# A change to a kernel

A Trainium2 kernel in raw Bass. Each change is traced through the code before it is run; then its result is given, and at the end why.

## The inputs

From the reference program:

~~~python
D_MODEL = 1024
BATCH = 1
SEQ = 1024
DEPTH = 1
GRID_W = 64
CTX_LEN = 256
D_MIX = D_MODEL
D_MLSTM = D_MIX // 2
D_CONV = D_MIX - D_MLSTM
M_HEADS = 4
V_DIM = D_MLSTM // M_HEADS
QK_DIM = V_DIM // 2
D_QK = M_HEADS * QK_DIM
N_GATES = 4 * M_HEADS
CHUNK = 128
CONV_WIDTH = 31
N_EXPERTS = 64
TOP_K = 8
D_EXPERT = D_MODEL // 4
D_SHARED = D_EXPERT
ROUTE_SCALE = 2.5
EXPERT_BLOCK = 128
EPS = 1e-6
IN_SPLITS = (D_QK, 2 * D_QK, 2 * D_QK + D_MLSTM, 2 * D_QK + 2 * D_MLSTM,
             2 * D_QK + 2 * D_MLSTM + N_GATES, 2 * D_QK + 2 * D_MLSTM + N_GATES + D_CONV)
D_IN = 2 * D_QK + 2 * D_MLSTM + N_GATES + 2 * D_CONV
CHUNK_2 = 64
LEFT_CHUNKS = 8
BAND = LEFT_CHUNKS + 1
ATTN_HEADS = 8
HEAD_DIM = 64
D_ATTN = ATTN_HEADS * HEAD_DIM
MAX_REL = 256
REL_FUTURE = CHUNK_2 - 1
N_REL = REL_FUTURE + MAX_REL + 1
D_SSM = D_MODEL // 2
SSM_GROUP = 16
SSM_GROUPS = D_SSM // SSM_GROUP
SSM_STATE = 64
STEP_MIN = 0.001
STEP_MAX = 0.1
N_BRANCH = 2
N_GROUPS = 4
TOP_K_2 = 2
def setup_inputs(seed=0):
    out = dict(first_inputs(seed))
    for name, value in second_inputs(seed + 1).items():
        if name != "x":
            out[name + "_2"] = value
    return out
def setup_inputs(seed=0):
    import zlib
    import numpy as np
    out = dict(_drawn_inputs(seed))
    spreads = {}
    factors = {'conv_ln_b': 2.819,
     'mix_norm_gain_2': 3.657,
     'b_gate_2': 8.0,
     'q_gain_2': 8.0,
     'k_gain_2': 5.985,
     'rel_bias_2': 5.44,
     'ssm_lambda_re_2': 64.0,
     'ssm_log_step_2': 18.887,
     'ssm_b_re_2': 31.728,
     'ssm_b_im_2': 24.624,
     'ssm_c_re_2': 28.848,
     'ssm_c_im_2': 24.952,
     'b_glu_2': 23.275,
     'group_bias_2': 46.705,
     'expert_bias_2': 33.413,
     'ssm_lambda_im_2': 6.289,
     'ffn_norm_gain_2': 4.721}
    for name, (base, spread) in spreads.items():
        noise = np.random.default_rng([zlib.crc32(name.encode()), seed]).standard_normal(out[name].shape)
        drawn = base * np.exp(spread * noise) if base else spread * noise
        out[name] = jnp.asarray(drawn.astype(out[name].dtype))
    for name, factor in factors.items():
        out[name] = (out[name] * factor).astype(out[name].dtype)
    return out
~~~

## The kernel

This version passes the check below. Parts that the changes do not touch are left out, as marked.

~~~python
import math
from contextlib import ExitStack
import concourse.bass as bass
from concourse import mybir
F32 = mybir.dt.float32
F32R = mybir.dt.float32r
I32 = mybir.dt.int32
ACT = mybir.ActivationFunctionType
ALU = mybir.AluOpType
AX_X = mybir.AxisListType.X
P = 128
D = 1024
KD = D // P
# ... lines 14 to 37 left out
        self.sem, self.n = nc.alloc_semaphore(name), 0
# ... lines 39 to 43 left out
    def link(self, eng, ins):
        self.then(ins)
        self.wait(eng)
# ... lines 47 to 50 left out
    s.nc, s.A, s.out = nc, A, out
    sb = lambda name, shape, dt=F32: nc.alloc_sbuf_tensor(name, shape, dt)
    s.psum = nc.alloc_psum_tensor("psum", [P, 8 * 512], F32)
    s.bank = [s.psum[:, i * 512:(i + 1) * 512] for i in range(8)]
    s.ident = sb("ident", [P, P])
# ... lines 56 to 72 left out
    s.act_c = Chain(nc, "act_own")
# ... lines 74 to 80 left out
def sem(s, name):
    s.sems.append(s.nc.alloc_semaphore(name))
    return s.sems[-1]
# ... lines 84 to 87 left out
def here(s):
    return -(-s.nc.sbuf_base // 32) * 32
# ... lines 90 to 95 left out
        sb = lambda n: s.mixer.enter_context(s.nc.sbuf_tensor(n, [P, self.ALL], F32))
        self.ss, self.rs = sb("norm_ss"), sb("norm_rs")
        self.landed = [sem(s, f"norm_landed{i}") for i in range(self.ALL)]
# ... lines 99 to 121 left out
    def inverse(self, dve, part):
        c, half = self.s.dve_c, self.part(part).stop // 2
        dve.wait_ge(self.summed_a, half)
        dve.wait_ge(self.summed_v, half)
        ss = self.columns(self.ss, part)
        c.link(dve, dve.tensor_scalar(ss, ss, 1.0 / D, EPS, ALU.mult, ALU.add))
        dve.reciprocal(ss, ss).then_inc(self.inverted, 1)
    def root(self, act, part):
        act.wait_ge(self.inverted, part + 1)
        act.activation(self.columns(self.rs, part), self.columns(self.ss, part), ACT.Sqrt).then_inc(self.rooted, 1)
# ... lines 132 to 136 left out
        act.activation(self.tile(i), self.tile(i), ACT.Copy, scale=self.rs[:, i:i + 1]).then_inc(self.scaled_a, 1)
# ... lines 138 to 142 left out
        to = s.hcT[:, k, :] if g == 0 else s.hT[:, k, (g - 1) * n:g * n]
# ... lines 144 to 183 left out
    nc, A = s.nc, s.A
# ... lines 185 to 303 left out
        self.s, self.at, self.slots, self.products, self.part, self.gain_row = s, at, slots, products, part, gain_row
        self.product_ready, self.added = sem(s, "ada_product_ready"), sem(s, "ada_added")
        self.ada_in = [sem(s, f"ada_in{i}") for i in range(2)]
        self.rows_in, self.gain_in = sem(s, "ada_rows_in"), [sem(s, f"ada_gain_in{i}") for i in range(2)]
        self.ada_used, self.finished = sem(s, "ada_used"), sem(s, "ada_finished")
    def load(self, pool):
        A, s = self.s.A, self.s
        src = A["w_ada"][0].rearrange("(h k p) n -> h p k n", p=P, h=2)
        for h in range(2):
            c0 = (2 + 3 * h) * D
            pool.dma_start(s.gpost[:, h, :], A["b_ada"][0:1, c0:c0 + D].to_broadcast([P, D])).then_inc(self.rows_in, 16)
        n_gain = 0
        for q in range(2 * self.TILES):
            j, kh = divmod(q, 2)
            if q >= 2:
                self.add(pool, q - 2)
                pool.wait_ge(self.ada_used, q - 1)
            c0 = 2 * D + j * 512
            pool.dma_start(self.slots[q % 2], src[kh][:, :, c0:c0 + 512]).then_inc(self.ada_in[q % 2], 16)
            if kh == 0 and (2 + j // 2) % 3 == 2:
                if n_gain >= 2:
                    pool.wait_ge(self.finished, n_gain - 1)
                name = ("g_post_mix", "g_post_ffn")[n_gain // 2]
                pool.dma_start(self.gain_row[:, j % 2, :], A[name][0:1, (j % 2) * 512:(j % 2) * 512 + 512].to_broadcast([P, 512])).then_inc(self.gain_in[j % 2], 16)
                n_gain += 1
        for q in range(2 * self.TILES - 2, 2 * self.TILES):
            self.add(pool, q)
# ... lines 331 to 342 left out
    def add(self, pool, q):
        j, kh = divmod(q, 2)
        to = self.part[:, j % 2, :]
        if kh == 0 and j >= 2:
            pool.wait_ge(self.tile_done, self.at[j - 2] + 1)
        for k in range(self.KH):
            n = self.KH * q + k
            pool.wait_ge(self.product_ready, n + 1)
            if kh == 0 and k == 0:
                pool.tensor_copy(to, self.products[:, n % 2, :]).then_inc(self.added, 1)
            else:
                pool.wait_ge(self.added, n)
                pool.tensor_tensor(to, to, self.products[:, n % 2, :], ALU.add).then_inc(self.added, 1)
# ... lines 356 to 365 left out
        section, half = 2 + j // 2, j % 2
# ... lines 367 to 392 left out
def stage_project(s):
    nc, A = s.nc, s.A
    plan = project_plan()
    by_act = ("kt", "gb")
    place = []
# ... lines 398 to 400 left out
        place.append(count[kind in by_act])
    first = {kind: min(i for i, p in enumerate(plan) if p[0] == kind) for kind in ("qk", "v", "kt", "gt", "o", "ga", "gb")}
    last_of = {kind: max(i for i, p in enumerate(plan) if p[0] == kind) for kind in ("qk", "v", "kt", "gt", "o", "ga", "gb")}
    gated = [i for i, entry in enumerate(plan) if entry[0] == "ga"]
    with nc.sbuf_tensor("b_gt", [P, 2, N_GT], F32) as b_gt:
        weights, ring, w_ready = s.mixer_weights, s.mixer_weights.ring, s.mixer_weights.ready
# ... lines 407 to 413 left out
        with nc.Block() as block, nc.sbuf_tensor("w_gt", [P, KD, N_GT], F32) as w_gt, \
                nc.sbuf_tensor("ada_part", [P, 2, 512], F32) as part, \
                nc.sbuf_tensor("ada_gain", [P, 2, 512], F32) as gain_row:
# ... lines 417 to 591 left out
        for to, g0 in ((V["LI"], 0), (V["FG"], H1)):
# ... lines 593 to 605 left out
        c.link(act, act.activation(AB, AB, ACT.Exp, scale=-1.0))
        act.activation(AB, AB, ACT.Ln, bias=1.0).then_inc(self.logs_ready, 1)
# ... lines 608 to 666 left out
        self.ring = s.nc.alloc_sbuf_tensor_at("w_ring", [P, 2, KD, 512], F32, offset=self.AT)
        self.w_in = s.A["w_in"][0].rearrange("(k p) n -> p k n", p=P)
        self.ready = {k: sem(s, f"w_{k}_in") for k in ("qk", "v", "gt", "o", "gab0", "gab1")}
    def load(self, sp, slot, c0, name, to=0, n=512):
        for k in range(0, KD, 4):
            sp.dma_start(self.ring[:, slot, k:k + 4, to:to + n], self.w_in[:, k:k + 4, c0:c0 + n]).then_inc(self.ready[name], 16)
# ... lines 673 to 686 left out
    sb = lambda name, shape: s.mixer.enter_context(nc.sbuf_tensor(name, shape, F32))
# ... lines 688 to 702 left out
    pairs = [(j, d, k) for j in range(STEPS) for d in range(2) for k in range(H1 // 2)]
# ... lines 704 to 713 left out
    halves = [(n, m) for n in range(2) for m in range(KC)]
# ... lines 715 to 717 left out
        sb = lambda n, shape: stack.enter_context(nc.sbuf_tensor(n, shape, F32))
# ... lines 719 to 722 left out
        NM_high, NM_low = (sb(f"NM_{n}", [NCOL, P]) for n in ("high", "low"))
        NM4 = [sb(f"NM4_{n}", [NCOL, H1, P]) for n in ("high", "low")]
# ... lines 725 to 943 left out
def stage_mix(s):
# ... lines 945 to 947 left out
    half = lambda u, k: s.bank[4 + 2 * (u % 2) + k // 2][:, (k % 2) * 2 * P:(k % 2 + 1) * 2 * P]
    to_hT = lambda u, k: s.hT[:, k, u * 2 * P:(u + 1) * 2 * P]
    gain = lambda k: s.vec[:, VEC["norm_g"] + k:VEC["norm_g"] + k + 1]
    with nc.Block() as block:
# ... lines 952 to 983 left out
        def _(act):
            act.wait_ge(h_inv, 1)
            act.activation(s.hs[:, :], s.hs[:, :], ACT.Sqrt).then_inc(h_root, 1)
            for u in range(NU):
                for i in (2 * u, 2 * u + 1):
                    n, m = divmod(i, KC)
                    g, b = VEC["conv_ln_g"] + m, VEC["conv_ln_b"] + m
                    s.act_c.then(act.activation(s.hT[:, KD // 2 + m, n * N:(n + 1) * N], s.y[:, m, n * N:(n + 1) * N], ACT.Silu,
                                                scale=s.vec[:, g:g + 1], bias=s.vec[:, b:b + 1]))
# ... lines 993 to 995 left out
class OutNorm:
    LAG = 2
    def __init__(self, s, name, stack, src_T, src_low, w_src, x_src, gain, shift, rows_to, keep, router, src_high=None, post=None, bias_src=None, y=None):
# ... lines 999 to 1002 left out
        sb = lambda n, shape, dt=F32: stack.enter_context(nc.sbuf_tensor(f"{name}_{n}", shape, dt))
        with nc.sbuf_tensor(f"{name}_w_low", [P, KD, D], F32) as self.w_low:
            pass
        self.w, self.w_high = sb("w", [P, KD, D]), sb("w_high", [P, KD, D])
# ... lines 1007 to 1010 left out
        self.gain_row = sb("gain", [P, D])
# ... lines 1012 to 1015 left out
        new = lambda x: sem(s, f"{name}_{x}")
        self.w_in = [new(f"w_in{i}") for i in range(KD // 2)]
        self.b_in, self.x_in, self.w_cut, self.w_ready, self.src_cut = (new(x) for x in ("b_in", "x_in", "w_cut", "w_ready", "src_cut"))
        self.src_ready = new("src_ready")
        self.spread, self.gain_set, self.shift_set = (new(x) for x in ("spread", "gain_set", "shift_set"))
        self.done, self.moved, self.y_summed, self.y_inverted, self.y_rooted, self.y_scaled = (
            new(x) for x in ("done", "moved", "y_summed", "y_inverted", "y_rooted", "y_scaled"))
        self.added = [new(f"added_{x}") for x in ("v", "p")]
        self.x_summed, self.x_inverted, self.x_rooted, self.scaled = (new(x) for x in ("x_summed", "x_inverted", "x_rooted", "scaled"))
# ... lines 1025 to 1035 left out
    split = staticmethod(lambda x: x.rearrange("p (q k) -> p k q", k=KD))
# ... lines 1037 to 1072 left out
    def products(self, pe, i, ks):
        R = self.R
        t, n = divmod(i, 2)
        to = self.s.bank[i % 4]
        rows, cols = slice(t * P, (t + 1) * P), slice(n * 512, (n + 1) * 512)
# ... lines 1078 to 1082 left out
    def turn(self, pe, t):
        s = self.s
        if self.router.raw:
            self.wait_x(pe, t)
            rows = s.x[:, t, :]
        else:
            self.wait_normed(pe, t)
            rows = self.y[:, t % self.SLOTS, :]
# ... lines 1091 to 1105 left out
    def tensor(self, pe):
# ... lines 1107 to 1119 left out
        def half(i):
# ... lines 1121 to 1154 left out
    def scalar(self, act):
# ... lines 1156 to 1177 left out
        def root(sums, inverted, rooted, t):
            act.wait_ge(inverted, t + 1)
            act.activation(sums[:, t:t + 1], sums[:, t:t + 1], ACT.Sqrt).then_inc(rooted, 1)
        def sum_x(t):
            self.wait_x(act, t)
            if self.post is not None:
                act.wait_ge(self.y_summed, t + 1)
            elif t >= 1:
                act.wait_ge(self.x_summed, t)
            act.activation(self.sq[:, :], s.x[:, t, :], ACT.Square, accum_out=self.sums[:, t:t + 1]).then_inc(self.x_summed, 1)
# ... lines 1188 to 1234 left out
    def add(self, eng, t):
        if t < 2:
            eng.wait_ge(self.x_in, 16 * NT)
        eng.wait_ge(self.y_scaled, t + 1)
        x = self.s.x[:, t, :]
        eng.tensor_tensor(x, x, self.y[:, t % self.SLOTS, :], ALU.add).then_inc(self.added[t % 2], 1)
# ... lines 1241 to 1246 left out
    def take(self, dve, t):
        s = self.s
        for i in (2 * t, 2 * t + 1):
            dve.wait_ge(self.done, i + 1)
            if i % 2 == 0 and t >= self.SLOTS and self.post is not None:
                dve.wait_ge(self.turned, 2 * (t - self.SLOTS + 1))
                dve.wait_ge(self.stored[t % self.SLOTS], 16 * (t // self.SLOTS))
            cols = slice((i % 2) * 512, (i % 2) * 512 + 512)
            other = self.b[:, cols] if self.post is not None else s.x[:, t, cols]
            to = self.y[:, t % self.SLOTS, cols] if self.post is not None else s.x[:, t, cols]
            dve.tensor_tensor(to, s.bank[i % 4], other, ALU.add).then_inc(self.moved, 1)
    def inverse(self, dve, sums, summed, inverted, t):
        one = sums[:, t:t + 1]
        dve.wait_ge(summed, t + 1)
        self.s.dve_c.link(dve, dve.tensor_scalar(one, one, 1.0 / D, EPS, ALU.mult, ALU.add))
        dve.reciprocal(one, one).then_inc(inverted, 1)
# ... lines 1263 to 1340 left out
class Moe:
    def __init__(self, s, name, E, K, F, direct, acc=None, second=None):
# ... lines 1343 to 1345 left out
        self.rows = nc.dram_tensor(f"{name}_rows", (T, D), F32, kind="Internal").ap()
        self.acc = nc.dram_tensor(f"{name}_acc", (T, D), F32, kind="Internal").ap() if acc is None else acc
        self.accs = [self.acc] if second is None else [self.acc, second]
# ... lines 1349 to 1353 left out
        self.follow, self.first_rows = None, None
# ... lines 1355 to 1358 left out
        self.raw_at = -(-s.nc.sbuf_base // 32) * 32
        self.raw = []
# ... lines 1361 to 1364 left out
        self.low = nc.alloc_sbuf_tensor_at(f"{name}_low", [P, self.RAW * 6144], F32, offset=self.raw_at)
        self.high = nc.alloc_sbuf_tensor_at(f"{name}_high", [P, self.HIGH * 4096], F32, offset=s.x_at)
        self.high_down = nc.alloc_sbuf_tensor_at(f"{name}_high_down", [P, self.RAW * 2048], F32, offset=s.x_at + self.HIGH * 4096 * 4)
        self.w_high, self.w_low = sem(s, f"{name}_w_high"), sem(s, f"{name}_w_low")
# ... lines 1369 to 1374 left out
    LANDING_AT = 221120
# ... lines 1376 to 1381 left out
    def cut_high(self, act, e, r, ep):
        act.wait_ge(self.gu_in[r], 32 * (ep + 1))
        for part in (self.GATE, self.UP):
            at = (r % 2) * 4096 + part.start
            act.activation(self.high[:, at:at + 2048].bitcast(F32R), self.raw[r][:, part], ACT.Copy).then_inc(self.w_high, 1)
        act.wait_ge(self.dn_in[r], 16 * (ep + 1))
        act.activation(self.high_down[:, r * 2048:(r + 1) * 2048].bitcast(F32R), self.raw[r][:, self.DOWN], ACT.Copy).then_inc(self.w_high, 1)
    def cut_low(self, dve, e, r, i):
        part = (self.GATE, self.UP, self.DOWN)[i]
        at = r * 6144 + part.start
        hi = self.high_down[:, r * 2048:(r + 1) * 2048] if i == 2 else self.high[:, (r % 2) * 4096 + part.start:(r % 2) * 4096 + part.stop]
        dve.wait_ge(self.w_high, 3 * e + i + 1)
        dve.tensor_tensor(self.low[:, at:at + 2048].bitcast(F32R), self.raw[r][:, part], hi, ALU.subtract).then_inc(self.w_low, 1)
    def add_slot(self, s, r):
        self.raw.append(self.buffers.enter_context(s.nc.sbuf_tensor(f"{self.name}_raw{r}", [P, 6144], F32)))
    def load_gate_up(self, sp, e, r):
        for part, src in zip((self.GATE, self.UP), self.sources):
            sp.dma_start(self.raw[r][:, part], src[bass.ds(e, 1), :, :].rearrange("o (p k) f -> p (o k f)", p=P)).then_inc(self.gu_in[r], 16)
    def load_down(self, sp, e, r):
        sp.dma_start(self.raw[r][:, self.DOWN].rearrange("p (k d) -> p k d", d=D),
                     self.sources[2][bass.ds(e, 1), :, :].rearrange("o (k p) d -> p (o k) d", p=P)).then_inc(self.dn_in[r], 16)
    def load(self, sp, e, r):
        self.load_gate_up(sp, e, r)
# ... lines 1405 to 1416 stand in the diff
    def load_x(self, sp):
        for t in range(self.TILES):
            sp.dma_start(self.s.x[:, t, :], self.x_src[t * P:(t + 1) * P, :]).then_inc(self.x_landed, 16)
    def wait(self, sp):
        for h in range(2):
            sp.wait_ge(self.landed[h], 16)
        sp.wait_ge(self.x_landed, 16 * self.TILES)
class Router1:
    HALF = NT // 2
    raw = False
# ... lines 1427 to 1429 left out
        self.s, self.mo, E = s, mo, mo.E
# ... lines 1431 to 1434 left out
    def hold(self, stack):
        E = self.mo.E
        sb = lambda n, shape: stack.enter_context(self.s.nc.sbuf_tensor(n, shape, F32))
# ... lines 1438 to 1441 left out
    def load(self, sp):
        A = self.s.A
        sp.dma_start(self.w[:, :, :], A["w_router"][0].rearrange("(p k) e -> p k e", p=P)).then_inc(self.w_in, 16)
        sp.dma_start(self.b[:, :], A["b_router"][0:1, :].to_broadcast([P, self.mo.E])).then_inc(self.w_in, 16)
# ... lines 1446 to 1503 left out
def stage_dispatch(s, mo, gate, mask, start, idx, row_w, side=None):
# ... lines 1505 to 1511 left out
    with ExitStack() as stack:
        sb = lambda n, shape, dt=F32: stack.enter_context(nc.sbuf_tensor(f"{name}_{n}", shape, dt))
        key, blocks, before = sb("key", [P, NT, E]), sb("blocks", [P, E]), sb("before", [P, NT + 1, E])
# ... lines 1515 to 1517 left out
        place, of_block = sb("place", [P, R]), sb("of_block", [P, R])
        weight, weight_high, weight_low = sb("weight", [P, R]), sb("weight_high", [P, R]), sb("weight_low", [P, R])
        found, value = sb("found", [P, R, E]), sb("value", [P, R, 3, NB])
        here, in_block = sb("here", [P, R, P]), sb("in_block", [P, R, NB])
# ... lines 1522 to 1564 left out
                def add(q):
                    pe.wait_ge(direct_ready, q + 1)
                    for j in range(R):
                        last = pe.matmul(lists, F(here[:, j, :]), F(value[:, j, :, :].rearrange("p c b -> p (c b)")),
                                         start=(q == 0 and j == 0), stop=(q == CHUNKS - 1 and j == R - 1 and not TL))
                    last.then_inc(direct_used, 1)
# ... lines 1571 to 1697 left out
def stage_experts(s, mo, start, idx, row_w):
# ... lines 1699 to 1702 left out
    with ExitStack() as stack:
        sb = lambda n, shape, dt=F32: stack.enter_context(nc.sbuf_tensor(f"{name}_{n}", shape, dt))
        for r in range(2, mo.RAW):
# ... lines 1706 to 1716 stand in the diff
        gu_done, silu_ready, hid_ready, hid_turned = (sem(s, f"{name}_{x}") for x in ("gu_done", "silu_ready", "hid_ready", "hid_turned"))
        hh_ready, hl_ready, down_done, y_ready = (sem(s, f"{name}_{x}") for x in ("hh_ready", "hl_ready", "down_done", "y_ready"))
# ... lines 1719 to 1728 left out
        def experts(eng, one):
            with eng.Fori(0, E // 4 - 1) as ep:
                end = None
                for b in range(4):
                    end = one(4 * ep + b, b, ep, False, end)
            end = None
            for b in range(4):
                end = one(E - 4 + b, b, E // 4 - 1, b == 3, end)
        with nc.Block() as block:
            @block.sync
            def _(sp):
# ... lines 1740 to 1746 left out
                        sp.wait_ge(down_done, after + 1 + HEAD)
                        mo.load_down(sp, 4 * ep + b, b)
# ... lines 1749 to 1759 stand in the diff
                    pool.wait_ge(gathered[q], 16 * n)
                    pool.sem_inc(rows_in, 1)
                def free_y(q, n):
                    pool.wait_ge(added[q], 16 * n)
                    pool.sem_inc(y_free, 1)
                def scatter(c, q, ready, n):
                    pool.tensor_copy(is_now[q][:, :], idx[:, bass.ds(c, 1)]).then_inc(is_set, 1)
                    pool.wait_ge(is_set, c + 1)
                    pool.wait_ge(y_ready, ready)
                    if len(mo.accs) == 1:
                        pool.wait_ge(added[1 - q], 16 * n)
# ... lines 1771 to 1784 left out
                end = first_block(pool, E)
                pairs = end >> 1
# ... lines 1787 to 1861 left out
            def _(act):
                def take(g, i):
                    act.wait_ge(turned, 2 * g + i + 1)
                    act.activation(R(xg_high[:, 4 * i:4 * i + 4, :]), bx[i].rearrange("p (k n) -> p k n", k=4), ACT.Copy).then_inc(xh_ready, 1)
# ... lines 1866 to 1889 left out
                take(0, 1)
                act.activation(y_blk[:, :].rearrange("p (a n) -> p a n", n=P), s.ones[:, :].rearrange("p (o n) -> p o n", o=1).to_broadcast([P, 2 * D // P, P]),
                               ACT.Copy, scale=0.0).then_inc(y_zero, 1)
                act.wait_ge(banks_zero, 2)
                act.wait_ge(y_zero, 1)
                experts(act, expert)
# ... lines 1896 to 1902 stand in the diff
                    dve.wait_ge(xh_ready, 2 * g + i + 1)
                    k = slice(4 * i, 4 * i + 4)
                    dve.tensor_tensor(R(xg_low[:, k, :]), bx[i].rearrange("p (k n) -> p k n", k=4), xg_high[:, k, :], ALU.subtract).then_inc(xl_ready, 1)
                def place(g):
                    dve.wait_ge(rows_in, g + 1)
                    dve.wait_ge(turned, 2 * g)
                    dve.tensor_copy(xg[:, :], landing[:, bass.ds((g & 1) * D, D)]).then_inc(moved, 1)
                def take_hidden(g):
                    dve.wait_ge(hh_ready, g + 1)
                    dve.tensor_tensor(R(hid_low[:, :, :]), bh[:, 0:F].rearrange("p (k n) -> p k n", k=KF), hid_high[:, :, :], ALU.subtract).then_inc(hl_ready, 1)
# ... lines 1913 to 1930 left out
                dve.tensor_copy(xg[:, :], landing[:, 0:D]).then_inc(moved, 1)
                dve.memset(bh, 0.0).then_inc(banks_zero, 1)
                take(0, 0)
                take(0, 1)
                dve.memset(both_y, 0.0).then_inc(banks_zero, 1)
# ... lines 1936 to 1941 stand in the diff
    HALF = NT
    EARLY = HALF + 2
    def __init__(self, s, mo):
        self.s, self.mo = s, mo
# ... lines 1946 to 1949 left out
        self.stored = [sem(s, f"sh_stored{i}") for i in range(self.Y)]
# ... lines 1951 to 1955 left out
        A = self.s.A
# ... lines 1957 to 1971 left out
        for slot in range(self.Y):
# ... lines 1973 to 2009 left out
    def place(self, i):
        t, n = divmod(i, 2)
        return self.y[:, t % self.Y, n * 512:(n + 1) * 512], self.s.bank[6 + i % 2]
    def move_act(self, act, i):
        to, bank = self.place(i)
# ... lines 2015 to 2018 left out
        to, bank = self.place(i)
# ... lines 2020 to 2023 left out
    nc, A = s.nc, s.A
    mo = Moe(s, "moe1", E1, TOP1, F1, 4, second=s.second_sum)
    gain, shift = (lambda k: s.mod[:, 3, k, 0:1]), (lambda k: s.mod[:, 2, k, 0:1])
    x_kept = nc.dram_tensor("x1_kept", (T, D), F32, kind="Internal").ap()
    mo.follow = s.first_weights = FirstWeights(s, x_kept)
    router = Router1(s, mo)
    mo.first_rows = router.shared
# ... lines 2031 to 2053 left out
GG = GRP // 2
# ... lines 2055 to 2060 left out
class RelativeBias:
# ... lines 2062 to 2065 left out
        self.at = here(s)
# ... lines 2067 to 2069 left out
    def load(self, sp):
        sp.dma_start(self.row[:, self.LO:self.LO + N_REL], self.s.A["rel_bias_2"][0]).then_inc(self.rel_in, 16)
# ... lines 2072 to 2090 left out
class SsmParameters:
# ... lines 2092 to 2094 left out
        sb = lambda name, shape: stack.enter_context(s.nc.sbuf_tensor(name, shape, F32))
# ... lines 2096 to 2121 left out
    def add(self, dve, o, a, b):
        self.s.dve_c.link(dve, dve.tensor_tensor(o, a, b, ALU.add))
# ... lines 2124 to 2161 left out
    def load(self, sp):
        A = self.s.A
        sp.dma_start(self.lam[:, 0, :], A["ssm_lambda_re_2"][0].rearrange("(g two) p -> g (two p)", two=2)).then_inc(self.ins, 16)
        sp.dma_start(self.lam[:, 1, :], A["ssm_lambda_im_2"][0].rearrange("(g two) p -> g (two p)", two=2)).then_inc(self.ins, 16)
        sp.dma_start(self.step2[:, :], A["ssm_log_step_2"][0].rearrange("(g two) -> g two", two=2)).then_inc(self.ins, 16)
        for r, n in enumerate(("ssm_b_re_2", "ssm_b_im_2")):
            sp.dma_start(self.B[:, r, :, :], A[n][0].rearrange("(g two) p c -> (two p) g c", two=2)).then_inc(self.b_in, 16)
        for r, n in enumerate(("ssm_c_re_2", "ssm_c_im_2")):
            src = A[n][0].rearrange("(g two) c p -> g c two p", two=2)
            for g in range(GG):
                q = (g % 8) * SG
                sp.dma_start(self.X[q:q + SG, 2 * r + g // 8, :].rearrange("c (two p) -> c two p", two=2), src[g]).then_inc(self.c_in, 16)
# ... lines 2174 to 2266 left out
class BlockEntry:
    Y = 4
    def __init__(self, s, stack, acc, keep, qk_T, qk_at, v_tok, wide_at, ssm, bias):
        self.s, self.acc, self.keep, self.ssm, self.bias = s, acc, keep, ssm, bias
# ... lines 2271 to 2274 left out
        at = here(s)
        self.ring = stack.enter_context(nc.sbuf_tensor("w2_ring", [P, 2, KD, 512], F32))
        self.w_low = nc.alloc_sbuf_tensor_at("w2_low", [P, 2, KD, 512], F32, offset=at)
        self.ss = stack.enter_context(nc.sbuf_tensor("qk_ss", [P, 2, NT * H2], F32))
# ... lines 2279 to 2285 stand in the diff
        self.y = v_tok[:, :, :].rearrange("p t n -> p (t n)").rearrange("p (a n) -> p a n", a=self.Y)
        spare = ssm.ES.rearrange("p g n -> p (g n)")
        self.gain_row, self.y_junk, self.x_junk = spare[:, 0:D], spare[:, D:2 * D], s.gpost[:, 0, :]
        self.post = s.gpost[:, 1, :]
# ... lines 2290 to 2297 stand in the diff
        self.y_summed, self.y_inverted, self.y_rooted, self.y_scaled = (new(f"y_{x}") for x in ("summed", "inverted", "rooted", "scaled"))
        self.x_summed, self.x_inverted, self.x_rooted, self.x_normed = (new(f"x_{x}") for x in ("summed", "inverted", "rooted", "normed"))
        self.added = new("added")
        self.tile_turned, self.h_ready, self.h_low_ready = new("tile_turned"), new("h_ready"), new("h_low_ready")
        self.w_cut, self.w_ready = new("w_cut"), new("w_ready")
        self.done, self.copied_v, self.copied_a, self.squared, self.reduced = (new(x) for x in ("done", "copied_v", "copied_a", "squared", "reduced"))
# ... lines 2304 to 2311 left out
    def wait_added(self, eng, t):
        eng.wait_ge(self.added, t + 1)
    def slot(self, t):
        return self.y[:, t % self.Y, :]
    def sync(self, sp):
# ... lines 2317 to 2337 stand in the diff
            if t == 5:
                sp.wait_ge(self.joined, self.Y)
                load_weights(1)
        self.bias.load(sp)
        self.bias.store(sp)
# ... lines 2343 to 2352 left out
    def turn_tile(self, pe, t):
# ... lines 2354 to 2357 left out
        for k in range(KD):
            last = pe.transpose(s.bank[4 + 2 * (t % 2) + k // 4][:, (k % 4) * P:(k % 4 + 1) * P], self.slot(t)[:, k * P:(k + 1) * P], s.ident[:, :])
            if k % 4 == 3:
                last.then_inc(self.tile_turned, 1)
    def product(self, pe, g, t):
        s, R = self.s, self.R
        i, rows = g * NT + t, slice(t * P, (t + 1) * P)
        to = s.bank[i % 4]
# ... lines 2366 to 2373 stand in the diff
            w_high, w_low = R(self.w_high[g][:, k, :]), R(self.w_cut_low[g][:, k, :])
            pe.matmul(to, x_high, w_high, start=(k == 0), stop=False)
            pe.matmul(to, x_high, w_low, start=False, stop=False)
            last = pe.matmul(to, x_low, w_high, start=False, stop=(k == KD - 1))
        last.then_inc(self.done, 1)
    def tensor(self, pe):
# ... lines 2380 to 2390 left out
        for i in range(16):
# ... lines 2392 to 2396 left out
            for t in range(4):
                last = pe.transpose(s.bank[4 + i % 4][:, t * P:(t + 1) * P], self.toks[g][:, n * 4 + t, m * P:(m + 1) * P], s.ident[:, :])
# ... lines 2399 to 2405 stand in the diff
            self.wait_copied(pool, g * NT + t)
            if i >= 2:
# ... lines 2408 to 2411 left out
    def add(self, eng, t):
        if t >= FirstWeights.TILES:
            eng.wait_ge(self.x_in[t], 16)
        eng.wait_ge(self.y_scaled, t + 1)
        x = self.s.x[:, t, :]
# ... lines 2417 to 2424 stand in the diff
    def copy_act(self, act, i):
        act.wait_ge(self.done, i + 1)
# ... lines 2427 to 2429 left out
        act.activation(self.toks[g][:, t, :], self.s.bank[i % 4], ACT.Copy).then_inc(self.copied_a, 1)
    def scalar(self, act):
        s, R, sums = self.s, self.R, self.sums
        def sum_y(t):
            if t < self.Y:
                act.wait_ge(self.joined, t + 1)
            else:
                act.wait_ge(self.acc_all[t % self.Y], 16)
            act.wait_ge(self.y_summed, t + 1)
            act.activation(self.y_junk, self.slot(t), ACT.Square, accum_out=sums[:, 0, t:t + 1]).then_inc(self.y_summed, 1)
        def root(which, t, inverted, rooted):
            act.wait_ge(inverted, t + 1)
            one = sums[:, which, t:t + 1]
            act.activation(one, one, ACT.Sqrt).then_inc(rooted, 1)
        def sum_x(t):
            self.wait_added(act, t)
            if t >= 1:
                act.wait_ge(self.x_summed, t)
            act.activation(self.x_junk, s.x[:, t, :], ACT.Square, accum_out=sums[:, 1, t:t + 1]).then_inc(self.x_summed, 1)
            act.dma_start(self.keep[t * P:(t + 1) * P, :], s.x[:, t, :]).then_inc(self.kept[t], 16)
        def take(t):
            for h in range(2):
                act.wait_ge(self.tile_turned, 2 * t + h + 1)
# ... lines 2453 to 2466 stand in the diff
            if t < NT:
                sum_y(t)
            if t - 2 < NT:
                take(t - 2)
            if t < NT:
                root(0, t, self.y_inverted, self.y_rooted)
# ... lines 2473 to 2493 left out
        for i in range(1, 16, 2):
            g, m, n = i // 8, (i % 8) // 2, i % 2
            act.wait_ge(self.turned, i + 1)
            act.activation(self.qk_T[g][:, m, n * 512:(n + 1) * 512], s.bank[4 + i % 4], ACT.Copy,
                           scale=s.gain_q[:, :] if g == 0 else s.vec2[:, 17:18]).then_inc(self.moved_a, 1)
    def vector(self, dve):
        s, R, sums, ssm = self.s, self.R, self.sums, self.ssm
        c = s.dve_c
        def inverse(which, t, summed, inverted):
            one = sums[:, which, t:t + 1]
            dve.wait_ge(summed, t + 2 - which)
            c.link(dve, dve.tensor_scalar(one, one, 1.0 / D, EPS, ALU.mult, ALU.add))
            dve.reciprocal(one, one).then_inc(inverted, 1)
        def scale(t):
            dve.wait_ge(self.y_rooted, t + 1)
            dve.scalar_tensor_tensor(self.slot(t), self.slot(t), sums[:, 0, t:t + 1], self.post, ALU.mult, ALU.mult).then_inc(self.y_scaled, 1)
        def norm(t):
            if t == 0:
                dve.wait_ge(self.gain_in, 16)
            dve.wait_ge(self.x_rooted, t + 1)
            self.wait_added(dve, t)
            dve.scalar_tensor_tensor(self.slot(t), s.x[:, t, :], sums[:, 1, t:t + 1], self.gain_row, ALU.mult, ALU.mult).then_inc(self.x_normed, 1)
        def take(t):
            for h in range(2):
                dve.wait_ge(self.h_ready, 2 * t + h + 1)
                part = (slice(None), slice(4 * h, 4 * h + 4), slice(t * P, (t + 1) * P))
# ... lines 2520 to 2531 stand in the diff
        def copy(i):
# ... lines 2533 to 2545 left out
        def norm_heads(g):
            dve.wait_ge(self.rooted, 1)
            flat = self.toks[g].rearrange("p a b -> p (a b)").rearrange("p (a e) -> p a e", e=HD)
            r = self.ss[:, g, :].rearrange("p (a o) -> p a o", o=1).to_broadcast([P, NT * H2, HD])
            dve.tensor_tensor(flat, flat, r, ALU.mult).then_inc(self.normed, 1)
        def restore(t):
# ... lines 2552 to 2571 stand in the diff
        self.add(dve, 2)
        for t in range(3, NT + 2):
            if t < NT:
                inverse(0, t, self.y_summed, self.y_inverted)
# ... lines 2576 to 2640 left out
        self.s, self.qT, self.kT, self.v_tok, self.bias, self.yT = s, qT, kT, v_tok, bias, yT
        sb = lambda name, shape: stack.enter_context(s.nc.sbuf_tensor(name, shape, F32))
# ... lines 2643 to 2802 left out
def stage_attention(s, qT, kT, v_tok, bias, yT, ssm):
    with ExitStack() as stack:
        at = Attention(s, stack, qT, kT, v_tok, bias, yT)
# ... lines 2806 to 2819 left out
def attention2(s, yT, yT_at, ssm, acc, keep):
    nc = s.nc
    s.gain_q_set = sem(s, "gain_q_set")
    with ExitStack() as ctx:
        sb = lambda name, shape: ctx.enter_context(nc.sbuf_tensor(name, shape, F32))
# ... lines 2825 to 2827 left out
        bias = RelativeBias(s, ctx)
# ... lines 2829 to 2836 left out
def stage_ssm(s, t, yT, br):
    nc, A = s.nc, s.A
# ... lines 2839 to 2844 left out
    Y = [x.rearrange("p (t n) -> p t n", t=L2) for x in u_half]
# ... lines 2846 to 2857 left out
    half = lambda b: slice(b * GG // 2, (b + 1) * GG // 2)
# ... lines 2859 to 3154 left out
        sb = lambda name, shape: ctx.enter_context(nc.sbuf_tensor(name, shape, F32))
# ... lines 3156 to 3163 left out
        nc, A = s.nc, s.A
        self.s, self.y = s, (yaT, ysT)
        self.y_low = (nc.alloc_sbuf_tensor_at("yaT_low", [P, 4, T], F32, offset=yaT_at), s.x_cut[:, 4:8, :])
        self.at = at
        place = lambda name, shape, skip: nc.alloc_sbuf_tensor_at(name, shape, F32, offset=at + skip)
# ... lines 3169 to 3174 left out
    def load(self, sp, u):
        q, c0 = u % 2, (u % KD) * P
        sp.dma_start(self.wb[:, q], self.wb_src[:, :, c0:c0 + P]).then_inc(self.wb_in[q], 16)
        for b in range(2):
            sp.dma_start(self.w[:, q, :, b, :], self.w_src[:, :, C2_GATE + b * D + c0:C2_GATE + b * D + c0 + P]).then_inc(self.w_in[q], 16)
def stage_branches(s, br, mT):
# ... lines 3181 to 3183 left out
    with nc.sbuf_tensor("wb_room", [P, 2, KD, P], F32), nc.sbuf_tensor("wb_high", [P, 2, KD, P], F32) as wb_high, \
            nc.sbuf_tensor("h_high", [P, KD, HALF], F32) as h_high, nc.sbuf_tensor("y_high", [P, 2, 4, HALF], F32) as y_high, \
            nc.sbuf_tensor("gw_high", [P, 2, KD, 2, P], F32) as w_high, \
            nc.sbuf_tensor("branch_sig", [P, 2, 2, 512], F32) as sig, nc.sbuf_tensor("branch_tmp", [P, 2, 512], F32) as tmp:
        done, sigged, merged, h_free = (sem(s, f"n_{x}") for x in ("done", "sigged", "merged", "h_free"))
        wb_cut, wb_ready, w_cut, w_ready = (sem(s, f"n_{x}") for x in ("wb_cut", "wb_ready", "w_cut", "w_ready"))
# ... lines 3190 to 3336 left out
    def load(self, sp):
        A, w, b, NL, w_in = self.s.A, self.w, self.b, self.NL, self.w_in
        sp.dma_start(w[:, :, 0:NG2], A["w_group_router_2"][0].rearrange("(k p) e -> p k e", p=P)).then_inc(w_in, 16)
        sp.dma_start(w[:, :, NG2:NL], A["w_expert_router_2"][0].rearrange("(k p) e -> p k e", p=P)).then_inc(w_in, 16)
        sp.dma_start(b[:, 0:NG2], A["group_bias_2"].to_broadcast([P, NG2])).then_inc(w_in, 16)
        sp.dma_start(b[:, NG2:NL], A["expert_bias_2"].to_broadcast([P, E2])).then_inc(w_in, 16)
# ... lines 3343 to 3346 left out
    def place(self, t):
        return self.s.bank[7 if t in range(*self.BATCHES[7]) else 6][:, t * self.NL:(t + 1) * self.NL]
# ... lines 3349 to 3444 left out
def block2(s, acc):
    nc, A = s.nc, s.A
    x_kept = nc.dram_tensor("x2_kept", (T, D), F32, kind="Internal").ap()
    with ExitStack() as merged:
# ... lines 3449 to 3456 left out
        with nc.sbuf_tensor("mT_cut", [P, KD, T], F32) as mT_cut:
# ... lines 3458 to 3489 left out
~~~

## The check

Each version is built for the chip and then run in the instruction-level simulator with its race detector on. The run must end, and the outputs must be finite and agree with the reference within bounds. A version can fail by a data race, a semaphore race, a deadlock, NaN or inf, wrong values, a read of memory that it has not written, or a refusal by the build. The simulator fills memory that was never written with NaN and refuses most reads of bytes that still belong to an earlier tile. The race detector takes semaphore waits and drains, with what follows from them, as order. Queue order serves between TensorE's matmuls and transposes, except in the row-tile case below; on another engine it does not order a compute instruction's write after an earlier compute instruction's read, whatever the distance. It also counts as data races, when nothing orders them, two engines on one PSUM bank and 32-partition quadrant, reads included; two matmuls from different row tiles of one tiling mode into one bank and quadrant; and two Pool instructions in which different Q7 cores both read or both write the same 16 partitions, the cores being counted from each operand's start partition. A wait on an engine's compute instruction covers its earlier compute instructions. Most reads of SBUF or PSUM bytes last written under another tensor's name are refused, padding included.

## Change 1, to the kernel above

~~~diff
--- before.py
+++ after.py
@@ -1405,12 +1405,34 @@
         self.load_down(sp, e, r)
 class FirstWeights:
     TILES = NT // 2
+    SUMS = 4
+    HIGH_AT, SUMS_AT, SECOND_AT = 194816, 154880, 211200
     def __init__(self, s, x_src):
         self.s, self.x_src, self.landed, self.x_landed = s, x_src, [sem(s, f"w2_first_in{h}") for h in range(2)], sem(s, "x2_in")
-    def load(self, sp, at):
+        self.cut, self.split = sem(s, "w2_first_cut"), sem(s, "w2_first_split")
+        self.sums_in = [s.nc.alloc_semaphore(f"sums_in{t}") for t in range(self.SUMS)]
+    def place(self, at):
+        nc = self.s.nc
+        self.raw = nc.alloc_sbuf_tensor_at("w2_first", [P, KD, 512], F32, offset=at)
+        self.low = nc.alloc_sbuf_tensor_at("w2_first_low", [P, KD, 512], F32, offset=at)
+        self.high = nc.alloc_sbuf_tensor_at("w2_first_high", [P, KD, 512], F32, offset=self.HIGH_AT)
+        self.first_sums = nc.alloc_sbuf_tensor_at("first_sums", [P, self.SUMS, D], F32, offset=self.SUMS_AT)
+        self.second_sums = nc.alloc_sbuf_tensor_at("second_sums", [P, self.SUMS, D], F32, offset=self.SECOND_AT)
+    def cut_high(self, act, h):
+        act.wait_ge(self.landed[h], 16)
+        half = slice(4 * h, 4 * h + 4)
+        act.activation(self.high[:, half, :].bitcast(F32R), self.raw[:, half, :], ACT.Copy).then_inc(self.cut, 1)
+    def cut_low(self, dve, h):
+        dve.wait_ge(self.cut, h + 1)
+        half = slice(4 * h, 4 * h + 4)
+        dve.tensor_tensor(self.low[:, half, :].bitcast(F32R), self.raw[:, half, :], self.high[:, half, :], ALU.subtract).then_inc(self.split, 1)
+    def load_sums(self, sp, accs):
+        for t in range(self.SUMS):
+            rows = slice(t * P, (t + 1) * P)
+            sp.dma_start(self.first_sums[:, t, :], accs[0][rows, :]).then_inc(self.sums_in[t], 16)
+            sp.dma_start(self.second_sums[:, t, :], accs[1][rows, :]).then_inc(self.sums_in[t], 16)
+    def load(self, sp):
         s = self.s
-        self.raw = s.nc.alloc_sbuf_tensor_at("w2_first", [P, KD, 512], F32, offset=at)
-        self.low = s.nc.alloc_sbuf_tensor_at("w2_first_low", [P, KD, 512], F32, offset=at)
         w_src = s.A["w_in_2"][0].rearrange("(k p) n -> p k n", p=P)
         for h in range(2):
             sp.dma_start(self.raw[:, 4 * h:4 * h + 4, :], w_src[:, 4 * h:4 * h + 4, 0:512]).then_inc(self.landed[h], 16)
@@ -1706,11 +1728,15 @@
             mo.add_slot(s, r)
         raw, RAW = mo.raw, mo.RAW
         low, high, high_down, landing = mo.low, mo.high, mo.high_down, mo.landing
-        xg, y_blk = sb("xg", [P, D]), sb("y_blk", [P, 2 * D])
+        is_now = [sb(f"is_now{q}", [P, 1], I32) for q in range(2)]
+        xg = sb("xg", [P, D])
+        y_blk = nc.alloc_sbuf_tensor_at(f"{name}_y_blk", [P, 2 * D], F32, offset=mo.LANDING_AT - 8 * D)
         xg_high, xg_low = sb("xg_high", [P, KD, P]), sb("xg_low", [P, KD, P])
         silu, hid = sb("silu", [P, F]), sb("hid", [P, F])
         hid_high, hid_low = sb("hid_high", [P, KF, P]), sb("hid_low", [P, KF, P])
-        is_now = [sb(f"is_now{q}", [P, 1], I32) for q in range(2)]
+        assert here(s) <= mo.LANDING_AT - 8 * D
+        if mo.follow:
+            mo.follow.place(mo.raw_at)
         gathered, added = mo.gathered, [sem(s, f"{name}_added{q}") for q in range(2)]
         rows_in, moved, y_free = (sem(s, f"{name}_{n}") for n in ("rows_in", "rows_moved", "y_free"))
         turned, xh_ready, xl_ready = (sem(s, f"{name}_{x}") for x in ("turned", "xh_ready", "xl_ready"))
@@ -1749,11 +1775,15 @@
                 if mo.follow:
                     after = first_block(sp, E - RAW + 1)
                     sp.wait_ge(down_done, after + 1 + HEAD)
-                    mo.follow.load(sp, mo.raw_at)
+                    mo.follow.load(sp)
                     end = first_block(sp, E)
                     sp.wait_ge(gu_done, end + HEAD)
                     mo.follow.load_x(sp)
                     mo.follow.wait(sp)
+                    pairs = end >> 1
+                    sp.wait_ge(added[0], 16 * (pairs + 3))
+                    sp.wait_ge(added[1], 16 * (pairs + 2))
+                    mo.follow.load_sums(sp, mo.accs)
             @block.gpsimd
             def _(pool):
                 def landed(q, n):
@@ -1896,7 +1926,14 @@
                 end = first_block(act, E)
                 weigh(end)
                 take_hidden(end)
+                if mo.follow:
+                    act.wait_ge(moved, end + 2)
+                    act.wait_ge(xl_ready, 2 * (end + 1))
+                    mo.follow.cut_high(act, 0)
                 weigh(end + 1)
+                if mo.follow:
+                    mo.follow.cut_high(act, 1)
+                    s.act_c.link(act, act.activation(xg[:, 0:1], s.ident[:, 0:1], ACT.Sqrt))
             @block.vector
             def _(dve):
                 def take(g, i):
@@ -1936,6 +1973,9 @@
                 place(1)
                 experts(dve, expert)
                 take_hidden(first_block(dve, E))
+                if mo.follow:
+                    for h in range(2):
+                        mo.follow.cut_low(dve, h)
 class Shared:
     KF, Y = F1 // P, 4
     CUTS = (11, 13)
@@ -2279,7 +2319,9 @@
         whole = bias.tile[:, :, :].rearrange("p h n -> p (h n)")
         self.h_high = nc.alloc_sbuf_tensor_at("h2_high", [P, KD, T], F32, offset=qk_at)
         high = lambda x, to: nc.alloc_sbuf_tensor_at(f"w2_high_{x}", [P, KD, 512], F32, offset=to)
-        self.w_high = (high("q", at), high("k", bias.at), high("v", wide_at))
+        first = s.first_weights
+        assert at == first.HIGH_AT and first.SECOND_AT == at + 16 * D
+        self.w_high = (first.high, high("k", bias.at), high("v", wide_at))
         self.w_raw = (s.first_weights.raw[:, :, :], self.ring[:, 1], self.ring[:, 0])
         self.w_cut_low = (s.first_weights.low[:, :, :], self.w_low[:, 1], self.w_low[:, 0])
         self.sq = whole[:, KD * 512:KD * 512 + 1024].rearrange("p (a n) -> p a n", a=2)
@@ -2290,8 +2332,7 @@
         self.sums = stack.enter_context(nc.sbuf_tensor("entry_sums", [P, 2, NT], F32))
         new = lambda x: sem(s, f"a_{x}")
         self.gain_in, self.ring_in = new("gain_in"), [None] + [[new(f"ring_in{g}{h}") for h in range(2)] for g in (1, 2)]
-        self.second = self.ring[:, 1].rearrange("p k n -> p (k n)").rearrange("p (t n) -> p t n", t=self.Y)
-        self.second_in, self.joined = [new(f"second_in{t}") for t in range(self.Y)], new("joined")
+        self.joined = new("joined")
         self.acc_all = [new(f"acc_all{i}") for i in range(self.Y)]
         self.acc_in, self.x_in = [new(f"acc_in{i}") for i in range(self.Y)], [new(f"x_in{t}") for t in range(NT)]
         self.kept = [new(f"kept{t}") for t in range(NT)]
@@ -2317,21 +2358,14 @@
         s, A = self.s, self.s.A
         w_src = A["w_in_2"][0].rearrange("(k p) n -> p k n", p=P)
         def load_acc(t):
-            if t >= self.Y:
-                sp.wait_ge(self.tile_turned, 2 * (t - self.Y + 1))
+            sp.wait_ge(self.tile_turned, 2 * (t - self.Y + 1))
             sp.dma_start(self.slot(t), self.acc[0][t * P:(t + 1) * P, :]).then_inc(self.acc_in[t % self.Y], 16)
         def load_x(t):
             sp.dma_start(s.x[:, t, :], s.first_weights.x_src[t * P:(t + 1) * P, :]).then_inc(self.x_in[t], 16)
         def load_weights(g):
             for h in range(2):
                 sp.dma_start(self.w_raw[g][:, 4 * h:4 * h + 4, :], w_src[:, 4 * h:4 * h + 4, g * 512:(g + 1) * 512]).then_inc(self.ring_in[g][h], 16)
-        def load_second(t):
-            sp.dma_start(self.second[:, t, :], self.acc[1][t * P:(t + 1) * P, :]).then_inc(self.second_in[t], 16)
-        for t in range(self.Y):
-            load_acc(t)
-            load_second(t)
-            if t == 1:
-                sp.dma_start(self.gain_row, A["mix_norm_gain_2"][0:1, :].to_broadcast([P, D])).then_inc(self.gain_in, 16)
+        sp.dma_start(self.gain_row, A["mix_norm_gain_2"][0:1, :].to_broadcast([P, D])).then_inc(self.gain_in, 16)
         for t in range(self.Y, NT):
             load_x(t)
             load_acc(t)
@@ -2366,8 +2400,8 @@
         if i >= 4:
             self.wait_copied(pe, i - 4)
         for k in range(KD):
-            if t == 0 and k % 4 == 0:
-                pe.wait_ge(self.w_ready, 2 * g + k // 4 + 1)
+            if g and t == 0 and k % 4 == 0:
+                pe.wait_ge(self.w_ready, 2 * (g - 1) + k // 4 + 1)
             if g == 0 and k % 4 == 0:
                 pe.wait_ge(self.h_low_ready, 2 * t + k // 4 + 1)
             x_high, x_low = R(self.h_high[:, k, rows]), R(s.hT_cut[:, k, rows])
@@ -2399,7 +2433,7 @@
             last.then_inc(self.turned, 1)
     def gpsimd(self, pool):
         for t in range(self.Y, NT):
-            pool.wait_ge(self.acc_in[t % self.Y], 16 * (t // self.Y + 1))
+            pool.wait_ge(self.acc_in[t % self.Y], 16 * (t // self.Y))
             pool.dma_start(self.slot(t), self.acc[1][t * P:(t + 1) * P, :], accum_op=ALU.add).then_inc(self.acc_all[t % self.Y], 16)
         for i in range(2 * NT):
             t, g = divmod(i, 2)
@@ -2417,8 +2451,7 @@
         eng.tensor_tensor(x, x, self.slot(t), ALU.add).then_inc(self.added, 1)
     def cut_weights(self, act, g):
         for h in range(2):
-            if g:
-                act.wait_ge(self.ring_in[g][h], 16)
+            act.wait_ge(self.ring_in[g][h], 16)
             if g == 2:
                 act.wait_ge(self.done, NT)
             act.activation(self.R(self.w_high[g][:, 4 * h:4 * h + 4, :]), self.w_raw[g][:, 4 * h:4 * h + 4, :], ACT.Copy).then_inc(self.w_cut, 1)
@@ -2453,14 +2486,14 @@
                 act.activation(R(self.h_high[:, 4 * h:4 * h + 4, t * P:(t + 1) * P]),
                                s.bank[4 + 2 * (t % 2) + h].rearrange("p (k q) -> p k q", k=4), ACT.Copy).then_inc(self.h_ready, 1)
         act.activation(self.y_junk[:, 0:1], s.ident[:, 0:1], ACT.Sqrt).then_inc(self.y_summed, 1)
-        self.cut_weights(act, 0)
         for t in range(2):
             sum_y(t)
             root(0, t, self.y_inverted, self.y_rooted)
-        for t in range(2):
-            sum_x(t)
-            root(1, t, self.x_inverted, self.x_rooted)
+        sum_x(0)
+        root(1, 0, self.x_inverted, self.x_rooted)
         take(0)
+        sum_x(1)
+        root(1, 1, self.x_inverted, self.x_rooted)
         sum_y(2)
         root(0, 2, self.y_inverted, self.y_rooted)
         for t in range(3, NT + 4):
@@ -2520,12 +2553,12 @@
                 dve.tensor_tensor(R(s.hT_cut[part]), s.bank[4 + 2 * (t % 2) + h].rearrange("p (k q) -> p k q", k=4), self.h_high[part],
                                   ALU.subtract).then_inc(self.h_low_ready, 1)
         def join(t):
-            dve.wait_ge(self.acc_in[t], 16)
-            dve.wait_ge(self.second_in[t], 16)
-            dve.tensor_tensor(self.slot(t), self.slot(t), self.second[:, t, :], ALU.add).then_inc(self.joined, 1)
-        def low_weights(g, halves=(0, 1)):
-            for h in halves:
-                dve.wait_ge(self.w_cut, 2 * g + h + 1)
+            first = s.first_weights
+            dve.wait_ge(first.sums_in[t], 32)
+            dve.tensor_tensor(self.slot(t), first.first_sums[:, t, :], first.second_sums[:, t, :], ALU.add).then_inc(self.joined, 1)
+        def low_weights(g):
+            for h in range(2):
+                dve.wait_ge(self.w_cut, 2 * (g - 1) + h + 1)
                 half = slice(4 * h, 4 * h + 4)
                 dve.tensor_tensor(R(self.w_cut_low[g][:, half, :]), self.w_raw[g][:, half, :], self.w_high[g][:, half, :],
                                   ALU.subtract).then_inc(self.w_ready, 1)
@@ -2552,20 +2585,20 @@
             dve.wait_ge(self.done, 2 * NT + t + 1)
             rows = slice(t * P, (t + 1) * P)
             dve.tensor_tensor(s.hT[:, :, rows], s.hT_cut[:, :, rows], self.h_high[:, :, rows], ALU.add).then_inc(self.restored, 1)
-        low_weights(0, (0,))
         join(0)
         join(1)
-        for t in range(2):
-            inverse(0, t, self.y_summed, self.y_inverted)
-            scale(t)
-            self.add(dve, t)
+        inverse(0, 0, self.y_summed, self.y_inverted)
+        scale(0)
+        self.add(dve, 0)
+        inverse(0, 1, self.y_summed, self.y_inverted)
+        scale(1)
         inverse(1, 0, self.x_summed, self.x_inverted)
         norm(0)
-        low_weights(0, (1,))
+        self.add(dve, 1)
+        join(2)
+        take(0)
         inverse(1, 1, self.x_summed, self.x_inverted)
-        join(2)
         norm(1)
-        take(0)
         inverse(0, 2, self.y_summed, self.y_inverted)
         join(3)
         scale(2)
~~~

### Trace

1. The hunks, in order.
 - `FirstWeights`: fixed offsets for `high`, `first_sums` and `second_sums`; new semaphores `cut`, `split` and `sums_in[0..3]`; `cut_high`, `cut_low` and `load_sums`; `place` takes over the allocations from `load`.
 - `stage_experts` buffers: `is_now` is allocated first, `y_blk` moves to a fixed offset, an assert is added.
 - Sync: waits on `added[0]` and `added[1]`, then `load_sums`. ACT: two `cut_high` calls and a Sqrt into `xg[:, 0:1]`. DVE: two `cut_low` calls.
 - `BlockEntry`: `w_high[0]` becomes `first.high`; `second` and its semaphores go; the loads for t=0..3 go.
 - `w_ready`, `w_cut` and `acc_in` counts are rebased; the opening order of ACT and DVE changes.

2. Addresses. `high` is [P, 8, 512] fp32, 16384 bytes: 194816 to 211200. `second_sums` is 4·4096 = 16384 bytes: 211200 to 227584. `ring` is 32768 bytes from `at`, and the assert sets `at` = 194816, so `high` is ring slot 0 and `second_sums` ring slot 1. `y_blk` is 8192 bytes from 221120 − 8192 = 212928 to 221120, ending at the landing, which runs to 229312. The Trainium skill gives 224 KiB = 229376 active bytes per partition, so every range is inside.

3. Does moving `y_blk` overrun the stack? Previously the stack held 4096 + 8192 + 8192 + 4096 bytes plus `is_now`; now it holds 8192 fewer. Ending by 221120 before means ending by 212928 now, for both Moe instances, and the assert tests exactly this. Nothing collides here.

4. `cut_high(act, 0)` writes 194816 to 203008 while the last block is finishing. The buffers that can lie there are `xg`, `xg_high` and `xg_low`. `moved >= end + 2` covers the last `place`; `xl_ready >= 2 * (end + 1)` covers DVE's last read of `xg_high`. PE's reads of `xg_high` and `xg_low` in the gate and up products precede the hidden bank that `take_hidden(end)` consumes on ACT just before. The ACT body of that helper is left out, but DVE's counterpart shows the hidden rows arriving through a PE transpose. The first half is ordered.

5. `cut_high(act, 1)` writes 203008 to 211200, where `hid_high` and `hid_low` may lie. It stands after `weigh(end + 1)`, which by its position drains the last down product; its wait is left out. The last reader of those halves is that product, so the placement fits.

6. Could `is_now` still be read by the last scatter inside `high`? It is now first in the stack, below `xg`, and `y_blk` is at 212928, beyond 211200. Those, and `idx`, from which `is_now` is copied, are the SBUF buffers the scatter needs after the last down product. Their absolute base depends on omitted lines, so only the relative placement can be confirmed.

7. Does the Sqrt into `xg[:, 0:1]` damage `high`? It would if `xg` started at or above 194816, for DVE's `cut_low` reads there. The base is not printed. Having `is_now` first is useful only if the stack starts below `high`, in which case column 0 of `xg` can also be below it. This stays an open risk, not a shown fault.

8. `cut_low` reads `raw` and `high` and writes `low` at the same address as `raw`, element for element, after `cut >= h + 1`. ACT read `raw` before incrementing `cut`, and ACT waited on `landed[h]`. Subtraction with two SBUF inputs starting at partition 0 is legal on DVE. Later matmuls read the names `w2_first_high` and `w2_first_low`, each written under that name.

9. `load_sums` writes 154880 to 171264 and 211200 to 227584, over expert slots, `y_blk` and the landing. Sync first waits for `added[0]` at 16·(pairs+3) and `added[1]` at 16·(pairs+2), the scatter completions. The last scatter follows `y_ready`, which follows the last products and their gathered rows, so those buffers are dead. The skill says a full DMA increment means the data has landed, so the `accs` rows read are final. Whether pairs+3 and pairs+2 match the tail on Pool is in left-out lines; the pair totals 2·pairs+5 DMAs.

10. `sums_in` spans stages. It is allocated by `nc.alloc_semaphore`, not `sem(s, ...)`, so it stays off `s.sems`. Each t receives 2·16 = 32, and `join(t)` waits for exactly 32: no intermediate value passes. `join` writes `slot(t)` from the two new names. `SUMS_AT` against `v_tok` cannot be checked in the printed lines; identical placement makes it an elementwise in-place add.

11. Counts in `BlockEntry`. `acc_in[t % 4]` now rises once per slot; t=4..7 waits 16·(t//4) = 16. `cut_weights` now serves g=1,2, so `w_cut` waits 2·(g−1)+h+1 are 1,2 then 3,4; `w_ready` on PE matches. For g=0 PE waits on `h_low_ready` and no longer on `w_ready`; the weight halves were made in the earlier block. `load_acc` for t=4 waits `tile_turned >= 2`, tile 0 turned.

12. Ring reuse: sync still waits `joined >= 4` before `load_weights(1)` overwrites ring slot 1, after all reads of `second_sums`. Slot 0 carries `w_high[0]`, and DVE/ACT use of g=2 still waits `done >= NT`; the issue line of that load is left out.

13. Opening order. DVE: join 0, 1; inverse(0,0); scale 0; add 0; inverse(0,1); scale 1; inverse(1,0); norm 0; add 1; join 2; take 0; inverse(1,1); norm 1; inverse(0,2); join 3; scale 2. ACT: y_summed 1; sum_y 0 (2), root; sum_y 1 (3), root; sum_x 0 needs `added` 1; root(1,0); take 0 needs tile 0 turned from norm 0; sum_x 1 needs `added` 2, issued before DVE's take 0; root(1,1); sum_y 2 needs `joined` 3, also issued earlier. DVE's take 0 needs ACT's take 0, which waits on nothing later in DVE. No cycle appears. `norm(0)` overwrites slot 0 only after `wait_added(dve, 0)`.

14. The forecast is a pass. The riskiest new accesses are the early writes into `high` and `load_sums` over live expert buffers; `xl_ready`, `weigh(end + 1)` and the `added` waits close them. What remains are the unprinted base of `xg`, the placement of `first_sums` and the scatter tail counts; a fault there would most likely appear as a data race.

Verdict before the run: it passes the check (chance of passing: 68 in 100).

### Result

The version passed the check. It also gave the right result on a Trainium2 chip.

## Why change 1 passed

A near version read memory that it had not written, or went out of bounds:

~~~text
RuntimeError: Attempt to read data for sbuf tensor v2_tok (id: 151) accessed memory that's potentially conflicting with
  - first_sums_5544 (line 1419, 
~~~

From that version to this one:

~~~diff
--- before.py
+++ after.py
@@ -2333,5 +2333,4 @@
         new = lambda x: sem(s, f"a_{x}")
         self.gain_in, self.ring_in = new("gain_in"), [None] + [[new(f"ring_in{g}{h}") for h in range(2)] for g in (1, 2)]
-        self.second = self.ring[:, 1].rearrange("p k n -> p (k n)").rearrange("p (t n) -> p t n", t=self.Y)
         self.joined = new("joined")
         self.acc_all = [new(f"acc_all{i}") for i in range(self.Y)]
@@ -2555,6 +2554,7 @@
                                   ALU.subtract).then_inc(self.h_low_ready, 1)
         def join(t):
-            dve.wait_ge(s.first_weights.sums_in[t], 32)
-            dve.tensor_tensor(self.slot(t), self.slot(t), self.second[:, t, :], ALU.add).then_inc(self.joined, 1)
+            first = s.first_weights
+            dve.wait_ge(first.sums_in[t], 32)
+            dve.tensor_tensor(self.slot(t), first.first_sums[:, t, :], first.second_sums[:, t, :], ALU.add).then_inc(self.joined, 1)
         def low_weights(g):
             for h in range(2):
~~~

The easiest break is the name under which the prefetched sums are read. `load_sums` lands them under `first_sums` and `second_sums`, in the earlier block. The checker refuses most reads of bytes last written under another tensor's name; that rule is the check's own, and the message applies it.

The near version kept `dve.tensor_tensor(self.slot(t), self.slot(t), self.second[:, t, :], ALU.add)`. `slot(t)` is a view of `v_tok`, so its read met bytes written as `first_sums`; the message names exactly `v2_tok` against `first_sums`. Its other operand, `self.second`, is a view of `ring`, whose slot 1 holds what landed as `second_sums`; the message as printed does not reach that pair.

This version reads `first.first_sums[:, t, :]` and `first.second_sums[:, t, :]` after `dve.wait_ge(first.sums_in[t], 32)`, and writes `slot(t)` as `v_tok`. Later reads of the slot therefore meet bytes written under its own name. The message also shows that `first_sums` and `v2_tok` overlap.

The same holds for `first.high` and `first.low`, read by the matmuls under the names that wrote them, and for `first.raw`, read by `cut_high` and `cut_low` under the name that `load` wrote. Two 16-increments per semaphore make the waited 32.

The trace in hindsight. Steps 8 and 10 decided it: weights read under the names written, and `join` reading "the two new names". Step 10 did not spell out the naming rule. Its doubt about `SUMS_AT` against `v_tok` is partly settled: the message shows overlap, not equal placement.

The counts of step 11 hold, and so does the order in step 13: `join(2)` stands before `take(0)` on DVE.

Steps 4, 5, 6, 7, 9 and 12 rested partly on left-out lines or inferred placement; the pass clears their races for this check.

To carry over. When a load is moved ahead into fixed-offset tensors that overlay a later stage's buffers, check that the first reader uses the names the load wrote, and that the result is then written under the later buffer's own name.
